# A change to a kernel

A Trainium2 kernel in raw Bass. Each change is traced through the code before it is run; then its result is given, and at the end why.

## The inputs

From the reference program:

~~~python
D_MODEL = 1024
BATCH = 1
SEQ = 256
DEPTH = 2
DEC_BATCH = 1
DEC_SEQ = 64
PAST_LEN = 512
CHUNK = 64
N_EVEN = (DEPTH + 1) // 2
N_ODD = DEPTH // 2
EPS = 1e-6
A_HEADS = 8
A_HEAD_DIM = 64
A_W = A_HEADS * A_HEAD_DIM
IDX_HEADS = 4
IDX_DIM = 64
TOPK_MAX = 256
Q_BLOCK = 64
N_BUCKETS = 32
MAX_DISTANCE = 128
B_HEADS = 4
B_KEY_DIM = 64
B_VAL_DIM = 128
B_KW = B_HEADS * B_KEY_DIM
B_VW = B_HEADS * B_VAL_DIM
B_GATE_RANK = 16
B_GATE_TAU = 16.0
C_HEADS = 8
C_HEAD_DIM = 128
C_W = C_HEADS * C_HEAD_DIM
CONV_WIDTH = 4
CONV_CH = 3 * C_W
D_FF = 2816
EVEN_SIZES = (A_W, A_W, A_W, IDX_HEADS * IDX_DIM, IDX_DIM, IDX_HEADS, B_KW, B_KW, B_VW, B_VW, B_GATE_RANK)
EVEN_IN = 3 * A_W + IDX_HEADS * IDX_DIM + IDX_DIM + IDX_HEADS + 2 * B_KW + 2 * B_VW + B_GATE_RANK
ODD_SIZES = (CONV_CH, C_W, C_HEADS, C_HEADS)
ODD_IN = CONV_CH + C_W + 2 * C_HEADS
kernel_name = 'streaming_dsa_gla_gdn_macaron_step'
~~~

The reference program's inputs, by name, type and shape:

~~~text
x_prompt: float32 [1, 256, 1024]
x_sample: float32 [1, 64, 1024]
cache_attn_k: float32 [1, 1, 512, 8, 64]
cache_attn_v: float32 [1, 1, 512, 8, 64]
cache_idx_k: float32 [1, 1, 512, 64]
state_gla: float32 [1, 1, 4, 64, 128]
state_delta: float32 [1, 1, 8, 128, 128]
state_conv: float32 [1, 1, 3, 3072]
ffn_norm: float32 [2, 2, 1024]
ffn_w_gate: float32 [2, 2, 1024, 2816]
ffn_w_up: float32 [2, 2, 1024, 2816]
ffn_w_down: float32 [2, 2, 2816, 1024]
mix_norm: float32 [2, 1024]
ev_w_in: float32 [1, 1024, 3412]
ev_q_norm: float32 [1, 64]
ev_k_norm: float32 [1, 64]
rel_bias: float32 [32, 8]
ev_gate_w2: float32 [1, 16, 256]
ev_gate_b2: float32 [1, 256]
ev_gla_norm: float32 [1, 128]
ev_w_out: float32 [1, 1024, 1024]
od_w_in: float32 [1, 1024, 4112]
od_conv_w: float32 [1, 4, 3072]
od_a_log: float32 [1, 8]
od_dt_bias: float32 [1, 8]
od_norm: float32 [1, 128]
od_w_out: float32 [1, 1024, 1024]
~~~

## The kernel

This version passes the check below. Parts that the changes do not touch are left out, as marked.

~~~python
from contextlib import ExitStack
import concourse.bass as bass
from concourse import mybir
ALU = mybir.AluOpType
ACT = mybir.ActivationFunctionType
F32 = mybir.dt.float32
F32R = mybir.dt.float32r
AX = mybir.AxisListType.X
P = 128
D = 1024
KT = D // P
TP, TS = 256, 64
T = TP + TS
# ... lines 14 to 16 left out
NCH = T // CH
# ... lines 18 to 20 left out
EPS = 1e-6
# ... lines 22 to 25 left out
A_H, A_D, A_PAIRS = 8, 64, 4
# ... lines 27 to 31 left out
C_H, C_D, C_PAIRS = 8, 128, 4
N_BUCKETS, MAX_DIST = 32, 128
# ... lines 34 to 46 left out
N_EV = 2 * len(EV_LOADS)
OD_TILES = list(range(8, 16)) + list(range(0, 8)) + list(range(16, 32))
N_OD = len(OD_TILES)
GU_FFN = [0, 22 + 14, 22 + 14 + 22, 22 + 14 + 22 + 22 + 16]
GU_EV = 22
# ... lines 52 to 57 stand in the diff
def bucket_runs():
    def bucket(rel):
        n, half = abs(rel), N_BUCKETS // 2
        exact = half // 2
        if n >= exact:
            j = max(j for j in range(half - exact + 1) if n ** exact >= exact ** exact * (MAX_DIST // exact) ** j)
            n = min(half - 1, exact + j)
        return n + (half if rel > 0 else 0)
# ... lines 66 to 73 left out
def build(nc, I, O):
    with ExitStack() as ctx:
# ... lines 76 to 79 left out
        PS = ctx.enter_context(nc.psum_tensor("PS", [P, 8 * 512], F32))
# ... lines 81 to 93 left out
        xT, _ = place("xT", KT, T)
# ... lines 95 to 102 left out
        rs, _ = place("rs", 1280)
# ... lines 104 to 110 left out
        def bank(b, n=512, at=0):
            return PS[:, b * 512 + at:b * 512 + at + n]
        def banks(b, m, n):
            return PS[:, b * 512:(b + m) * 512].rearrange("p (a c) -> p a c", a=m)[:, :, 0:n]
        def view(t, at, *dims):
            n = 1
            for d in dims:
                n *= d
            flat = t[:, at:at + n]
            if len(dims) == 1:
                return flat
            names = "abcd"[:len(dims)]
            return flat.rearrange(f"p ({' '.join(names)}) -> p {' '.join(names)}",
                                  **{n_: d for n_, d in zip(names, dims)})
        act = view(RA, 0, FT, T)
        squares = view(RA, 0, KT, T)
# ... lines 127 to 142 left out
        square = view(RB, n, T); n += T
# ... lines 144 to 193 left out
        Dm = view(RB, n, NCH, C_PAIRS, P); n += 2560
# ... lines 195 to 200 left out
        colG = view(RB, n, 2, NCH, C_PAIRS); n += 40
        egc = view(RB, n, NCH, C_PAIRS); n += 20
        ncol = view(RB, n, NCH, C_PAIRS); n += 20
        bhalf = view(RB, n, NCH, C_PAIRS); n += 20
        klc = view(RB, n, NCH, C_PAIRS); n += 20
# ... lines 206 to 209 left out
        cv = view(RB, n, 3, C_PAIRS, NCH, P); n += 24 * T
# ... lines 211 to 213 left out
        uT = view(RB, n, NCH, C_PAIRS, P); n += 2560
        At = view(RB, n, NCH, C_PAIRS, P); n += 2560
        Kl = view(RB, n, NCH, C_PAIRS, P); n += 2560
        lm_at = n
        Lm = view(RB, n, NCH, C_PAIRS, P); n += 2560
        Vb = Lm
        assert n <= high_at, n
        tT = view(RA, 0, NCH, C_PAIRS, P)
        yT = view(RA, 2560, NCH, C_PAIRS, P)
        vnew = view(RA, 5120, C_PAIRS, 2, P)
        Rr = view(RA, 6144, C_PAIRS, P)
# ... lines 225 to 236 left out
        tanh_g = view(rs, 0, 2, T)
        gated = view(rs, 640, 2, T)
# ... lines 239 to 263 left out
        sq_done, total_ready, norm_sum, norm_recip, norm_rstd, h_ready = (sem(s) for s in (
            "sq_done", "total_ready", "norm_sum", "norm_recip", "norm_rstd", "h_ready"))
        consts = sem("consts")
        params_in, x_in, caches_in, small_in, out_sem = (sem(s) for s in (
            "params_in", "x_in", "caches_in", "small_in", "out_sem"))
# ... lines 269 to 314 left out
                if DN_FFN[f] <= n < DN_FFN[f] + KT:
                    return lo_done, halves_before(f, FT + n - DN_FFN[f] + 1)
            return dn_done, n + 1
        X_FFN = [0, 16, 24, 40]
        X_EV, X_OD = 8, 32
# ... lines 320 to 326 stand in the diff
        s = {k: sem("ev_" + k) for k in names.split()}
        names = ("evac ab_in ab_pe conv th silu zero_v masks g1 g2 g_rows col_pe cols_ready row_pe "
                 "row_used dexp sq sum recip rstd kq_ready kk_pe kk_used kt_evac vt_pe "
                 "vt_evac t1 u1_pe u1_evac bm y_pe y_evac t_pe u_pe t_upd u_upd cs_pe cs_evac eg qe ks_pe r_ready "
                 "vn_pe vn_evac o_pe s_pe s_upd osq osum orecip orstd osp zt og states ds_in gexp spread")
# ... lines 332 to 334 left out
        def _(sp):
            def load_gu(n):
                if n >= 2:
                    sp.wait_ge(*gu_free(n - 2))
                for dst, src in gu_source(n):
                    sp.dma_start(dst, src).then_inc(gu_loaded[n % 2], 16)
            def load_dn(n):
                if n >= 2:
                    sp.wait_ge(*dn_free(n - 2))
                dst, src = dn_source(n)
                sp.dma_start(dst, src).then_inc(dn_loaded[n % 2], 16)
            def ffn(f, following):
                wg, wu = ffn_w(I["ffn_w_gate"], f), ffn_w(I["ffn_w_up"], f)
                with sp.Fori(1, FT // 2) as i:
                    for slot in range(2):
                        sp.wait_ge(lo_done, halves_before(f, slot - 1) + 4 * i)
                        for j, w in enumerate((wg, wu)):
                            dst = gu[:, slot, j * 1024:(j + 1) * 1024].rearrange("p (k c) -> p k c", k=KT)
                            sp.dma_start(dst, w[:, :, bass.ds(256 * i + P * slot, P)]).then_inc(gu_loaded[slot], 16)
# ... lines 354 to 359 left out
                with sp.Fori(1, KT // 2) as i:
                    for slot in range(2):
                        sp.wait_ge(lo_done, halves_before(f, FT + slot - 1) + 4 * i)
                        sp.dma_start(dn[:, slot, :].rearrange("p (k c) -> p k c", k=FT),
                                     wd[:, :, bass.ds(256 * i + P * slot, P)]).then_inc(dn_loaded[slot], 16)
# ... lines 365 to 370 stand in the diff
            sp.dma_start(ipn, I["cache_idx_k"][0, 0].rearrange("(t p) d -> p t d", p=P)).then_inc(caches_in, 16)
            sp.dma_start(Sg5,
                         I["state_gla"][0, 0].rearrange("(a b) d e -> a (b d) e", b=2).rearrange("a q e -> q a e")).then_inc(caches_in, 16)
            sp.dma_start(w2[0:B_RANK, :], I["ev_gate_w2"][0]).then_inc(caches_in, 16)
            ffn(0, GU_EV)
# ... lines 376 to 379 left out
            sp.wait_ge(gu_done, GU_EV + len(EV_LOADS))
# ... lines 381 to 385 left out
            sp.wait_ge(x_upd, X_FFN[1] + 2)
            sp.wait_ge(out_sem, 16 * 8)
            sp.dma_start(Sd[:, 1, :, :], I["state_delta"][0, 0].rearrange("h d e -> d h e")).then_inc(o["ds_in"], 16)
            ffn(2, GU_OD)
            sp.wait_ge(x_upd, X_OD + 2)
            for at, c0, width in ((0, 4 * D, 16), (16, 4 * D, 16), (32, 4 * D + C_H, C_H)):
                sp.dma_start(wab[:, :, at:at + width],
# ... lines 393 to 397 left out
            sp.wait_ge(gu_done, GU_OD + 16)
# ... lines 399 to 404 left out
        def _(pe):
            mm, tr = pe.matmul, pe.transpose
            def prologue():
                pe.wait_ge(consts, 1)
                pe.wait_ge(x_in, 32)
                for i in range(3):
                    rows = P if i < 2 else TS
                    for half in range(2):
                        for k in range(4):
                            ins = tr(bank(2 * i + half)[:, k * P:k * P + rows],
                                     xnat[0:rows, i, (4 * half + k) * P:(4 * half + k + 1) * P], ident[0:rows, 0:rows])
                        ins.then_inc(pro_pe, 1)
                pe.wait_ge(params_in, 16 * 11)
                tr(bank(6)[:, 0:54], rs[0:54, 0:P], ident[0:54, 0:54])
                tr(bank(6)[:, 54:150], rs[0:96, P:2 * P], ident[0:96, 0:96])
                tr(bank(6)[:, 150:222], rs[0:72, 2 * P:3 * P], ident[0:72, 0:72]).then_inc(pro_pe, 1)
            def norm(r):
                if r == 0:
                    pe.wait_ge(pro_evac, 7)
                    for k in range(KT):
                        if k % 2 == 0:
                            pe.wait_ge(sq_done, k // 2 + 1)
                        ins = mm(bank(6, T), ones[:, :], squares[:, k, :], start=(k == 0), stop=(k == KT - 1))
# ... lines 428 to 495 left out
            def even():
# ... lines 497 to 507 left out
                for l in range(len(EV_LOADS)):
# ... lines 509 to 514 left out
                        combine_x()
                    if l == 6:
                        raw_scores_y()
                    if l == 7:
                        combine_y()
# ... lines 520 to 527 stand in the diff
                attention()
                pe.wait_ge(s["ob_ready"], 4)
                pe.wait_ge(s["pv_evac"], 5)
                project_out(DN_EV, X_EV)
            def key_token_rows():
# ... lines 533 to 549 left out
            def combine_x():
                pe.wait_ge(s["raw_used"], 1)
                pe.wait_ge(s["dwi_ready"], 1)
# ... lines 553 to 561 left out
            def combine_y():
                pe.wait_ge(s["raw_used"], 2)
                pe.wait_ge(s["comb_used"], 1)
                weigh(4, bank(7)[CH:P, :], lambda p: rYS[:, p, 0:512])
                weigh(4, bank(4)[CH:P, 0:64], lambda p: rYS[:, p, 512:NK_S])
                weigh(1, bank(4)[0:CH, 128:256], lambda p: rY1[:, p, :], s["comb"])
            def head_sums(squared, free, n_free, done):
                pe.wait_ge(free, n_free)
                for p in range(4):
                    pe.wait_ge(squared, p + 1)
# ... lines 572 to 578 stand in the diff
            def token_rows():
                pe.wait_ge(s["ev_evac"], N_EV)
                pe.wait_ge(s["k_ready"], 4)
                pe.wait_ge(s["gate_used"], 1)
                for name, first, src, done in (("v", 0, T_V, s["vtr"]), ("k", 4, T_K, s["ktr"])):
# ... lines 584 to 589 left out
            def gla():
                pe.wait_ge(s["q_ready"], 8)
# ... lines 592 to 687 left out
                scores(4)
                turn(4)
                values(4)
            def odd():
                for l in range(16):
# ... lines 693 to 712 stand in the diff
                value_rows((4,))
                recurrence()
                pe.wait_ge(o["og"], NCH)
                project_out(DN_OD, X_OD)
            def gates():
# ... lines 718 to 730 left out
            def gate_rows(half):
                if half == 0:
                    pe.wait_ge(o["cols_ready"], 1)
                else:
                    pe.wait_ge(o["row_used"], 1)
                    pe.wait_ge(o["eg"], 1)
                for h in range(4):
                    ins = mm(bank(4 + h, T), ident[0:C_H, 4 * half + h:4 * half + h + 1].to_broadcast([C_H, P]),
                             growv(2)[0:C_H, :], start=True, stop=True)
                ins.then_inc(o["row_pe"], 1)
# ... lines 741 to 747 stand in the diff
                             start=True, stop=True)
                ins.then_inc(o["sum"], 1)
            def key_rstd(g):
                pe.wait_ge(o["rstd"], g + 1)
                if g:
                    pe.wait_ge(o["kq_ready"], g)
                for u in range(10):
                    ins = mm(PS[:, 2048 + u * P:2048 + (u + 1) * P], hcol[:, g, u:u + 1].to_broadcast([P, P]),
                             ident[:, :], start=True, stop=True)
                ins.then_inc(o["spread"], 1)
            def kview(p, c):
                return cv[:, 1, p, c, :]
            def qview(p, c):
                return cv[:, 0, p, c, :]
            def key_products():
                pe.wait_ge(o["kq_ready"], 4)
                for c in range(NCH):
# ... lines 765 to 767 left out
                    for p in range(C_PAIRS):
# ... lines 769 to 772 left out
            def first_inverse():
                for c in range(NCH):
                    pe.wait_ge(o["t1"], c + 1)
                    if c == 0:
                        pe.wait_ge(o["kt_evac"], NCH)
                    else:
                        pe.wait_ge(o["u1_evac"], c)
                    for p in range(C_PAIRS):
                        ins = tr(bank(7)[:, p * P:(p + 1) * P], tT[:, c, p, :], ident[:, :])
                    ins.then_inc(o["u1_pe"], 1)
            def double_inverse(level):
                def y(c):
# ... lines 785 to 790 left out
                    for p in range(C_PAIRS):
                        ins = mm(bank(4 + m % 2)[:, p * P:(p + 1) * P], Dm[:, c, p, :], uT[:, c, p, :], start=True, stop=True)
                    ins.then_inc(o["y_pe"], 1)
                def tu(c):
# ... lines 795 to 798 left out
                    if level < 4:
                        if m:
                            pe.wait_ge(o["t_upd"], m)
                        for p in range(C_PAIRS):
# ... lines 803 to 806 left out
                    for p in range(C_PAIRS):
                        ins = mm(bank(7)[:, p * P:(p + 1) * P], tT[:, c, p, :], yT[:, c, p, :], start=True, stop=True)
                    ins.then_inc(o["u_pe"], 1)
                if level == 0:
                    pe.wait_ge(o["u1_evac"], NCH)
# ... lines 812 to 817 left out
            def value_rows(chunks):
                for c in chunks:
# ... lines 820 to 824 left out
                    for p in range(C_PAIRS):
                        ins = tr(bank(c % 4)[:, p * P:(p + 1) * P], cv[:, 2, p, c, :], ident[:, :])
                    ins.then_inc(o["vt_pe"], 1)
            def out_sums(n_):
                pe.wait_ge(o["osq"], n_ + 1)
                for p in range(C_PAIRS):
# ... lines 831 to 833 left out
            def out_rstd(n_):
# ... lines 835 to 837 left out
                for p in range(C_PAIRS):
# ... lines 839 to 841 left out
            def recurrence():
                pe.wait_ge(o["u_upd"], 5 * NCH)
                pe.wait_ge(o["vt_evac"], NCH)
                pe.wait_ge(o["qe"], C_PAIRS)
# ... lines 846 to 848 left out
                for n_, c in enumerate(CHUNK_ORDER):
# ... lines 850 to 854 left out
                    for p in range(C_PAIRS):
# ... lines 856 to 863 left out
                    for p in range(C_PAIRS):
                        ins = mm(bank(1)[:, p * P:(p + 1) * P], uT[:, c, p, :], Rr[:, p, :], start=True, stop=True)
# ... lines 866 to 869 left out
                    for p in range(C_PAIRS):
# ... lines 871 to 877 left out
                    for p in range(C_PAIRS):
# ... lines 879 to 895 left out
            def epilogue():
                pe.wait_ge(x_upd, X_FFN[3] + 2 + KT)
                for i in range(3):
                    rows = P if i < 2 else TS
                    for half in range(2):
                        for k in range(4):
                            ins = tr(bank(2 * i + half)[0:rows, k * P:(k + 1) * P],
                                     xT[:, 4 * half + k, i * P:i * P + rows], ident[:, :])
# ... lines 904 to 914 left out
        def _(sc):
            act_ = sc.activation
            steps = [0]
            def link(ins):
                steps[0] += 1
                ins.then_inc(act_step, 1)
                sc.wait_ge(act_step, steps[0])
            def copy(out, in_, scale=1.0):
                return act_(out, in_, ACT.Copy, scale=scale)
            def prologue():
# ... lines 925 to 930 left out
                for r0, r1, at, src in rows:
                    sc.dma_start(rs[r0:r1, at:at + P], src).then_inc(params_in, 16)
                for row, name in ((C_QN, "ev_q_norm"), (C_KN, "ev_k_norm")):
                    for par in range(2):
                        sc.dma_start(rs[row:row + 1, par * A_D:(par + 1) * A_D], I[name]).then_inc(params_in, 16)
# ... lines 936 to 939 left out
                for i in range(3):
                    n_ = P if i < 2 else TS
                    for half in range(2):
                        sc.wait_ge(pro_pe, 2 * i + half + 1)
                        copy(xT[:, 4 * half:4 * half + 4, i * P:i * P + n_],
                             bank(2 * i + half).rearrange("p (k c) -> p k c", k=4)[:, :, 0:n_]).then_inc(pro_evac, 1)
                sc.wait_ge(pro_pe, 7)
                copy(cols[:, 0:222], bank(6, 222)).then_inc(pro_evac, 1)
            def root(r):
                sc.wait_ge(norm_recip, r + 1)
                act_(rstd, rstd, ACT.Sqrt).then_inc(norm_rstd, 1)
            def split_gate_up(f, slot, c, i):
# ... lines 952 to 965 left out
                for j in range(2):
                    copy(w_parts[:, slot, 0, j * 1024:(j + 1) * 1024], gu[:, slot, j * 1024:(j + 1) * 1024])\
                        .then_inc(hi_done, 1)
            def split_down(f, slot, m, i):
# ... lines 970 to 975 left out
                for j in range(2):
                    w = slice(j * FT * P // 2, (j + 1) * FT * P // 2)
                    copy(w_parts[:, slot, 0, w], dn[:, slot, w]).then_inc(hi_done, 1)
            def split_mix(n, t):
# ... lines 980 to 984 left out
                for half in range(2):
                    if t >= 2 and half == 0:
# ... lines 987 to 989 left out
                    copy(w_mix[:, j, 0, half * 512:(half + 1) * 512].rearrange("p (k c) -> p k c", k=4),
                         raw[:, 4 * half:4 * half + 4, :]).then_inc(mix_hi, 1)
            def h_high(r, h32):
                for k in range(KT):
                    sc.wait_ge(h_made, KT * (r // 3) + k + 1)
                    copy(h_hi[:, k, :], h32[:, k, :]).then_inc(h_hi_done, 1)
            def ffn(f, gain, x_base):
                def tanh(slot, c, i):
                    sc.wait_ge(scaled, FT * f + 1 + c + 2 * i)
# ... lines 999 to 1009 stand in the diff
                with sc.Fori(0, FT // 2 - 1) as i:
                    split_gate_up(f, 0, 2, i)
                    tanh(1, 1, i)
                    split_gate_up(f, 1, 3, i)
# ... lines 1014 to 1022 left out
            def even():
                split_mix(GU_EV, 0)
                split_mix(GU_EV, 1)
                for p in range(A_PAIRS):
                    sc.wait_ge(s["kct_pe"], p + 1)
                    copy(kcT[:, p, :], bank(p)).then_inc(s["kct_evac"], 1)
                sc.wait_ge(s["kct_pe"], 5)
                copy(kiT[0:IDX_D, TP:TP + PAST], bank(7)[0:IDX_D, :])
                copy(kiT[IDX_D:P, TP:TP + PAST], bank(7)[0:IDX_D, :]).then_inc(s["kct_evac"], 1)
                root(NORM_EV)
                h_high(NORM_EV, h32_even)
                for l, tiles in enumerate(EV_LOADS):
                    for j, done in ((0, gu_half), (1, gu_done)):
# ... lines 1036 to 1039 left out
                        if T_VB <= t < T_VB + 4:
                            dst = vbx[:, (t - T_VB) // 2, :, (t % 2) * CH:(t % 2 + 1) * CH]
                            copy(dst, bank(t % 4, T).rearrange("p (c t) -> p c t", t=CH)).then_inc(s["ev_evac"], 1)
                        else:
                            copy(pr[0:w, t, :], bank(t % 4, T)[0:w, :]).then_inc(s["ev_evac"], 1)
# ... lines 1045 to 1049 left out
                    if l == 5:
                        for p in range(4):
                            sc.wait_ge(s["ev_evac"], T_Q + p + 1)
                            act_(sqE[:, p, :], pr[:, T_Q + p, :], ACT.Square).then_inc(s["qsq"], 1)
# ... lines 1054 to 1059 left out
                    if l == 9:
                        sc.wait_ge(s["qsum"], 1)
                        for p in range(4):
                            act_(sqE[:, p, :], pr[:, T_K + p, :], ACT.Square).then_inc(s["ksq"], 1)
                        sc.wait_ge(s["qk_recip"], 1)
                        act_(rs[:, 0:4 * T], rs[:, 0:4 * T], ACT.Sqrt).then_inc(s["qk_rstd"], 1)
                    if l == 11:
                        sc.wait_ge(s["qk_recip"], 2)
                        act_(rs[:, 0:4 * T], rs[:, 0:4 * T], ACT.Sqrt).then_inc(s["qk_rstd"], 1)
                sc.wait_ge(s["g_neg"], 1)
                link(act_(gx2, gx2, ACT.Exp))
                act_(gx2, gx2, ACT.Ln, bias=1.0).then_inc(s["g_ln"], 1)
                for name, dst, first in (("v", vtok, 0), ("k", ktok, 4)):
                    for i in range(3):
                        n_ = P if i < 2 else TS
                        sc.wait_ge(s[name + "tr"], i + 1)
                        copy(dst[0:n_, i, :], bank(first + i)[0:n_, :]).then_inc(s[name + "tok_evac"], 1)
# ... lines 1077 to 1084 left out
                copy(vp, PS[:, 0:1280].rearrange("p (u e) -> p u e", e=P)).then_inc(s["vp_evac"], 1)
                sc.wait_ge(s["kl_pe"], 1)
                copy(kl_bd, PS[:, 1536:2816].rearrange("p (a c e) -> p a c e", a=2, e=P)).then_inc(s["kl_evac"], 1)
                sc.wait_ge(s["go_pe"], 1)
                for p in range(B_PAIRS):
                    copy(oT[:, 4 + 2 * p:6 + 2 * p, :].rearrange("p a (c t) -> p c a t", t=CH),
# ... lines 1091 to 1093 left out
                act_(sqE, oT[:, 4:8, :], ACT.Square).then_inc(s["gsq"], 1)
# ... lines 1095 to 1097 left out
                act_(rs[:, 0:4 * T], rs[:, 0:4 * T], ACT.Sqrt).then_inc(s["grstd"], 1)
# ... lines 1099 to 1104 left out
                def turned(b):
# ... lines 1106 to 1109 left out
                    for kt, bk in enumerate([[4], [5], [4, 5], [4, 5], [5, 6, 7, 0, 1]][b]):
                        w = min(P, nk - kt * P)
                        ins = copy(pT[0:w, pt_slot(b) + kt, :], bank(bk)[0:w, :])
# ... lines 1113 to 1124 left out
            def odd():
                def tile_out(t):
# ... lines 1127 to 1130 left out
                    if t < 24:
                        if t >= 4:
                            sc.wait_ge(o["conv"], t - 3)
                        copy(qp[:, t % 4, 3:259], bank(t % 4, TP))
                        copy(qp[:, t % 4, 262:326], bank(t % 4)[:, TP:T]).then_inc(o["evac"], 1)
                    else:
                        copy(zT[:, t - 24, :], bank(t % 4, T)).then_inc(o["evac"], 1)
# ... lines 1138 to 1142 left out
                def square(g):
                    sc.wait_ge(o["silu"], 4 * g + 4)
                    if g:
                        sc.wait_ge(o["sum"], g)
                    act_(sq4, group(g), ACT.Square).then_inc(o["sq"], 1)
                def root(g):
                    sc.wait_ge(o["recip"], g + 1)
                    act_(hcol[:, g, :], hcol[:, g, :], ACT.Sqrt).then_inc(o["rstd"], 1)
# ... lines 1151 to 1155 left out
                    link(act_(growv(1)[0:C_H, :], growv(1)[0:C_H, :], ACT.Exp))
                    act_(growv(1)[0:C_H, :], growv(1)[0:C_H, :], ACT.Ln, bias=1.0).then_inc(o["g2"], 1)
                for t in range(N_OD):
                    tile_out(t)
                    if t == 1:
# ... lines 1161 to 1204 stand in the diff
                        sc.wait_ge(o["y_pe"], m + 1)
                        if level:
                            sc.wait_ge(o["u_pe"], m - NCH + 1)
                        copy(yT[:, c, :, :], bank(4 + m % 2).rearrange("p (a c) -> p a c", a=4)).then_inc(o["y_evac"], 1)
                sc.wait_ge(o["bm"], 25)
                for c in range(NCH):
                    sc.wait_ge(o["vt_pe"], c + 1)
                    for p in range(C_PAIRS):
                        ins = copy(Vb[:, c, p, :], bank(c % 4)[:, p * P:(p + 1) * P], bhalf[:, c, p:p + 1])
# ... lines 1214 to 1219 left out
                for n_, c in enumerate(CHUNK_ORDER):
# ... lines 1221 to 1223 left out
                    for par in range(2):
                        h = slice(par * CH, (par + 1) * CH)
                        ins = copy(vnew[h, :, par, :], bank(1)[h, :].rearrange("p (a e) -> p a e", a=4))
# ... lines 1227 to 1231 left out
                    copy(oT[:, :, c * CH:(c + 1) * CH], bank(2).rearrange("p (h t) -> p h t", t=CH))
                    act_(sqO, bank(2), ACT.Square).then_inc(o["osq"], 1)
                root_out(NCH - 1)
                sc.wait_ge(o["cs_pe"], 1)
                copy(csr[0:6, 0:2048], PS[0:6, 0:2048])
                copy(csr[0:6, 2048:3072], PS[0:6, 3072:4096]).then_inc(o["cs_evac"], 1)
            def epilogue():
                for i in range(3):
                    n_ = P if i < 2 else TS
                    for half in range(2):
                        sc.wait_ge(pro_pe, 7 + 2 * i + half + 1)
                        copy(ytok[0:n_, i, half * 512:(half + 1) * 512], bank(2 * i + half)[0:n_, :])\
# ... lines 1244 to 1253 left out
            root(NORM_OD)
# ... lines 1255 to 1260 left out
        def _(ve):
            tt, ts, stt, cp = ve.tensor_tensor, ve.tensor_scalar, ve.scalar_tensor_tensor, ve.tensor_copy
            steps = [0]
            def link(ins):
                steps[0] += 1
                ins.then_inc(dve_step, 1)
                ve.wait_ge(dve_step, steps[0])
            def mean_square_recip(r):
                ve.wait_ge(norm_sum, r + 1)
                link(ts(rstd, bank(6, T), 1.0 / D, EPS, ALU.mult, ALU.add))
                ve.reciprocal(rstd, rstd).then_inc(norm_recip, 1)
                ve.wait_ge(norm_rstd, r + 1)
            def norm(r, gain, h32, h_lo_):
                mean_square_recip(r)
                for k in range(KT + 1):
                    if k < KT:
                        stt(h32[:, k, :], xT[:, k, :], cols[:, gain + k:gain + k + 1], rstd, ALU.mult, ALU.mult)\
# ... lines 1278 to 1282 left out
            def split(f, raw, slot, c, i):
                for j in range(2):
                    half = raw[:, slot, j * raw.shape[2] // 2:(j + 1) * raw.shape[2] // 2]
                    w = slice(j * raw.shape[2] // 2, (j + 1) * raw.shape[2] // 2)
                    ve.wait_ge(hi_done, halves_before(f, c) + 1 + j + 4 * i)
                    tt(w_parts[:, slot, 1, w], half, w_parts[:, slot, 0, w].bitcast(F32), ALU.subtract).then_inc(lo_done, 1)
            def ffn(f, gain):
                act_hi_32 = act_hi[:, :].bitcast(F32)
                mids = (2 * FT + KT) * f
                def activate(slot, c, i):
# ... lines 1293 to 1297 left out
                    stt(gated[:, slot, :], tanh_g[:, slot, :], 1.0, gated[:, slot, :], ALU.add, ALU.mult)\
# ... lines 1299 to 1307 left out
                def residual(slot, m, i):
# ... lines 1309 to 1312 left out
                    stt(xm, tanh_g[:, slot, :], 0.25, xm, ALU.mult, ALU.add).then_inc(x_upd, 1)
                xf = xT[:, :, :].rearrange("p k t -> p (k t)")
                for k in range(KT):
                    ve.wait_ge(h_hi_done, KT * NORM_FFN[f] + k + 1)
                    stt(h_lo[:, k, :], xT[:, k, :], cols[:, gain + k:gain + k + 1], h_hi[:, k, :].bitcast(F32),
# ... lines 1318 to 1338 left out
            def residual(base_dn):
                for m in range(KT):
                    ve.wait_ge((dn_half, dn_done)[m % 2], half_count(base_dn, m))
                    tt(xT[:, m, :], bank(4 + m % 2, T), xT[:, m, :], ALU.add).then_inc(x_upd, 1)
# ... lines 1343 to 1346 left out
            def even():
# ... lines 1348 to 1370 left out
                tt(dwi, istk.unsqueeze(1).to_broadcast([P, 10, CH]),
                   wcol.rearrange("p c a -> p (c a)").unsqueeze(2).to_broadcast([P, 10, CH]), ALU.mult)\
                    .then_inc(s["dwi_ready"], 1)
# ... lines 1374 to 1377 left out
                def penalty(pen, work):
                    ts(pen[0:CH, :], work, TAKEN, -BIG, ALU.not_equal, ALU.mult)
                    return ts(pen[CH:P, :], work, TAKEN, -BIG, ALU.not_equal, ALU.mult)
# ... lines 1381 to 1384 left out
                cp(workX[0:CH, 0:192], bank(7)[0:CH, 0:192]).then_inc(s["comb_used"], 1)
                ve.wait_ge(s["comb_used"], 1)
# ... lines 1387 to 1390 left out
                cp(workY[CH:P, 0:512], bank(7)[CH:P, :])
                cp(workY[CH:P, 512:NK_S], bank(4)[CH:P, 0:64])
                cp(workY[0:CH, 0:128], bank(4)[0:CH, 128:256]).then_inc(s["comb_used"], 1)
                ve.wait_ge(s["comb_used"], 2)
                take8(workY, TOP_P // 8)
# ... lines 1396 to 1402 stand in the diff
                take8(workY, left // 2)
                ve.wait_ge(s["qk_rstd"], 1)
                ve.wait_ge(s["zero"], 2)
                for p in range(A_PAIRS):
                    for par in range(2):
                        h = slice(par * A_D, (par + 1) * A_D)
                        ins = stt(qbd[h, :, p, par * CH:(par + 1) * CH],
                                  pr[h, T_Q + p, :].rearrange("p (c t) -> p c t", t=CH), cols[h, C_QN:C_QN + 1],
                                  rs[h, p * T:(p + 1) * T].rearrange("p (c t) -> p c t", t=CH), ALU.mult, ALU.mult)
                        ins.then_inc(s["q_ready"], 1)
                ve.wait_ge(s["q_ready"], 8)
                head_rstd(s["ksum"], 2)
                take8(workY, left - left // 2)
                link(penalty(penS, workY[CH:P, :]))
                ve.wait_ge(s["qk_rstd"], 2)
                for p in range(A_PAIRS):
                    stt(pr[:, T_K + p, :], pr[:, T_K + p, :], cols[:, C_KN:C_KN + 1], rs[:, p * T:(p + 1) * T],
                        ALU.mult, ALU.mult).then_inc(s["k_ready"], 1)
                ve.wait_ge(s["gate_pe"], 1)
                for j in range(2):
                    ins = ts(gx[:, j, :], bank(4 + j, T), cols[:, C_B2 + j:C_B2 + j + 1], None, ALU.add)
                ins.then_inc(s["gate_used"], 1)
                ve.wait_ge(s["gate_used"], 1)
                stt(gx2, gx, -1.0, gx, ALU.mult, ALU.min).then_inc(s["g_neg"], 1)
                ve.wait_ge(s["g_ln"], 1)
                link(stt(gx, gx, 0.0, gx2, ALU.min, ALU.subtract))
                for p in range(B_PAIRS):
                    for c in range(NCH):
                        w = slice(c * CH, (c + 1) * CH)
                        ins = ve.tensor_tensor_scan(gB[:, p, w], ones[:, 0:CH], gx[:, p, w], 0.0, ALU.mult, ALU.add)
# ... lines 1433 to 1460 left out
                for c in (4, 0, 1, 2, 3):
                    src, dst = (5, 6) if c == 4 else (c, c + 1)
                    for p in range(B_PAIRS):
                        u = p * NCH + c
                        ins = stt(Sg(dst)[:, p, :], Sg(src)[:, p, :], es[:, p, c:c + 1], PS[:, u * P:(u + 1) * P],
                                  ALU.mult, ALU.add)
# ... lines 1467 to 1470 left out
                link(ts(view(rs, 0, 4, T), banks(0, 4, T), 1.0 / B_V, EPS, ALU.mult, ALU.add))
                ve.reciprocal(rs[:, 0:4 * T], rs[:, 0:4 * T]).then_inc(s["grecip"], 1)
# ... lines 1473 to 1475 left out
                stt(th, th, 1.0, pr[:, T_RB:T_RB + 4, :].rearrange("p a b -> p (a b)"), ALU.add, ALU.mult)
                link(stt(oT[:, 4:8, :], oT[:, 4:8, :], cols[:, C_GLA:C_GLA + 1], view(rs, 0, 4, T), ALU.mult, ALU.mult))
# ... lines 1478 to 1480 left out
                def logits(b):
# ... lines 1482 to 1488 left out
                    if b < 4:
# ... lines 1490 to 1492 left out
                        ins = stt(L, src, A_D ** -0.5, biasT[:, :, k0:NK_S], ALU.mult, ALU.add)
                    else:
                        nk = NK_S
                        stt(L[:, :, 0:512], PS[:, 0:2048].rearrange("p (a c) -> p a c", a=4), A_D ** -0.5,
                            biasT[:, :, 0:512], ALU.mult, ALU.add)
                        ins = stt(L[:, :, 512:NK_S], bank(4, 256).rearrange("p (a c) -> p a c", a=4), A_D ** -0.5,
                                  biasT[:, :, 512:NK_S], ALU.mult, ALU.add)
                    ins.then_inc(s["l_done"], 1)
                    ve.wait_ge(s["l_done"], b + 1)
                    if b:
                        pen = (None, pen1, pen2, pen3, penS)[b]
                        link(tt(L, L, pen.unsqueeze(1).to_broadcast([P, A_PAIRS, nk]), ALU.add))
                    link(ve.tensor_reduce(mx[:, b, 0, :], L, AX, ALU.max))
                    ts(mx[:, b, 1, :], mx[:, b, 0, :], -1.0, None, ALU.mult).then_inc(s["nmx"], 1)
# ... lines 1507 to 1512 left out
                def heads_out(b):
                    ve.wait_ge(s["pv_pe"], b + 1)
                    for par in range(2):
                        h = slice(par * A_D, (par + 1) * A_D)
# ... lines 1517 to 1538 left out
            def odd():
# ... lines 1540 to 1543 left out
                ts(g[3], bank(4, T)[32:32 + C_H, :], -80.0, -1.0, ALU.max, ALU.mult)
                link(ts(g[0], bank(4, T)[0:C_H, :], cols[0:C_H, 223:224], None, ALU.add))
                stt(g[1], g[0], -1.0, g[0], ALU.mult, ALU.min).then_inc(o["g1"], 1)
                ve.wait_ge(o["g2"], 1)
                link(ts(g[3], g[3], 1.0, None, ALU.add))
                ve.reciprocal(g[3], g[3])
                link(stt(g[0], g[0], 0.0, g[1], ALU.max, ALU.add))
                link(ts(g[0], g[0], cols[0:C_H, 224:225], -1.0, ALU.mult, ALU.mult))
                for c in range(NCH):
                    w = slice(c * CH, (c + 1) * CH)
                    ins = ve.tensor_tensor_scan(g[2][:, w], ones[0:C_H, 0:CH], g[0][:, w], 0.0, ALU.mult, ALU.add)
                ins.then_inc(o["g_rows"], 1)
                def conv(t):
# ... lines 1557 to 1563 left out
                    link(ts(c_, buf[:, 0:323], cols[:, C_CONV + tile_:C_CONV + tile_ + 1], None, ALU.mult))
                    for j in range(1, 4):
                        at = C_CONV + 24 * j + tile_
                        ins = stt(c_, buf[:, j:j + 323], cols[:, at:at + 1], c_, ALU.mult, ALU.add)
# ... lines 1568 to 1570 left out
                def silu(t):
# ... lines 1572 to 1574 left out
                    for c0, c1, at in ((0, 4, 0), (4, 5, TP + 3)):
                        ins = stt(dst[:, c0:c1, :], th2[:, t % 2, at:at + CH * (c1 - c0)].rearrange("p (c t) -> p c t", t=CH),
                                  1.0, cring[:, t % 4, at:at + CH * (c1 - c0)].rearrange("p (c t) -> p c t", t=CH),
                                  ALU.add, ALU.mult)
                    ins.then_inc(o["silu"], 1)
                def columns():
                    ve.wait_ge(o["col_pe"], 1)
                    for par in range(2):
                        ins = cp(colG[par * CH:(par + 1) * CH, :, :, :].rearrange("p w c a -> p (w c) a"),
                                 bank(6, 80)[0:CH, :].rearrange("p (u h) -> p u h", h=8)[:, :, par:8:2])
                    ins.then_inc(o["cols_ready"], 1)
# ... lines 1586 to 1592 stand in the diff
                       banks(4, 4, T).rearrange("p h (c t) -> p h c t", t=CH)[:, :, :, CH - 1])
                    for pp in range(2):
                        p = 2 * half + pp
                        for c in range(NCH):
                            row = banks(4 + 2 * pp, 2, T)[:, :, c * CH:(c + 1) * CH]
                            for dst, mask in ((At, maskI), (Dm, maskS)):
                                ins = stt(dst[:, c, p, :].rearrange("p (a t) -> p a t", a=2), row, colG[:, 0, c, p:p + 1],
                                          mask.rearrange("p (a t) -> p a t", a=2), ALU.subtract, ALU.add)
                    if half == 1:
# ... lines 1602 to 1606 left out
                    ins.then_inc(o["row_used"], 1)
                def head_rstd(g_):
                    ve.wait_ge(o["sum"], g_ + 1)
                    link(ts(hcol[:, g_, :], bank(7)[:, 10 * g_:10 * g_ + 10], 0.25, EPS, ALU.mult, ALU.add))
                    ve.reciprocal(hcol[:, g_, :], hcol[:, g_, :]).then_inc(o["recip"], 1)
                def unit_heads(g_):
                    ve.wait_ge(o["spread"], g_ + 1)
                    scale = 0.5 if g_ < 2 else 0.5 * C_D ** -0.5
                    c_ = group(g_)
                    stt(c_, c_, scale, PS[:, 2048:2048 + 4 * T], ALU.mult, ALU.mult).then_inc(o["kq_ready"], 1)
                    ve.wait_ge(o["kq_ready"], g_ + 1)
                for t in range(24):
# ... lines 1619 to 1646 stand in the diff
                for c in range(NCH):
                    ve.wait_ge(o["kk_pe"], c + 1)
                    for p in range(C_PAIRS):
                        ins = stt(Lm[:, c, p, :], bank(4)[:, p * P:(p + 1) * P], colG[:, 1, c, p:p + 1], Dm[:, c, p, :],
                                  ALU.mult, ALU.mult)
# ... lines 1652 to 1654 left out
                ve.wait_ge(o["eg"], 2)
                for p in range(C_PAIRS):
                    c_ = cv[:, 0, p, :, :].rearrange("p c (a t) -> p c a t", a=2)
                    tt(c_, c_, expG[:, 2 * p:2 * p + 2, :].rearrange("p a (c t) -> p c a t", t=CH), ALU.mult)\
                        .then_inc(o["qe"], 1)
                for c in range(NCH):
                    ve.wait_ge(o["kk_used"], 2 * NCH)
                    link(tt(tT[:, c, :, :], Lm[:, c, :, :], lev[:, 0:1, :].to_broadcast([P, C_PAIRS, P]), ALU.mult))
                    tt(tT[:, c, :, :], ident[:, :].unsqueeze(1).to_broadcast([P, C_PAIRS, P]), tT[:, c, :, :],
                       ALU.subtract).then_inc(o["t1"], 1)
                for level in range(5):
                    for c in range(NCH):
                        m = level * NCH + c
                        ve.wait_ge(o["u_pe"], m + 1)
                        if level == 0:
                            ve.wait_ge(o["t1"], NCH)
                            ve.wait_ge(o["u1_evac"], NCH)
# ... lines 1672 to 1675 left out
                        tt(uT[:, c, :, :], uT[:, c, :, :], bank(7).rearrange("p (a c) -> p a c", a=4), ALU.subtract)\
                            .then_inc(o["u_upd"], 1)
                def out_norm(n_):
                    ve.wait_ge(o["osum"], n_ + 1)
                    link(ts(ocol[:, n_, :], bank(7)[:, 4 * n_:4 * n_ + 4], 1.0 / C_D, EPS, ALU.mult, ALU.add))
# ... lines 1681 to 1688 left out
                for n_, c in enumerate(CHUNK_ORDER):
# ... lines 1690 to 1693 left out
                    for p in range(C_PAIRS):
                        ins = stt(Rr[:, p, :], bank(0)[:, p * P:(p + 1) * P], ncol[:, c, p:p + 1], Vb[:, c, p, :],
                                  ALU.mult, ALU.add)
# ... lines 1697 to 1702 left out
                    for h in range(C_H):
                        ins = stt(state_after(c)[:, h, :], state_before(c)[:, h, :], es8[:, h, c:c + 1],
                                  bank(3 + h // 4)[:, (h % 4) * P:(h % 4 + 1) * P], ALU.mult, ALU.add)
                    ins.then_inc(o["s_upd"], 1)
                    if n_ == 0:
                        ve.wait_ge(o["zt"], 1)
                        link(stt(zth, zth, 1.0, zT, ALU.add, ALU.mult))
# ... lines 1710 to 1727 left out
        def _(po):
            steps = [0]
            def link(ins):
                steps[0] += 1
                ins.then_inc(pool_step, 1)
                po.wait_ge(pool_step, steps[0])
# ... lines 1734 to 1763 left out
            def squares_of(r, x_base):
                for k in range(KT):
                    po.wait_ge(x_upd, x_base - KT + k + 3)
                    if k:
                        link(po.tensor_tensor(square, xT[:, k, :], xT[:, k, :], ALU.mult))
                        ins = po.tensor_tensor(total, total, square, ALU.add)
                    else:
                        ins = po.tensor_tensor(total, xT[:, k, :], xT[:, k, :], ALU.mult)
# ... lines 1772 to 1774 left out
            def split_mix(n, t):
                j = t % 2
                raw = gu[:, n % 2, :].rearrange("p (k c) -> p k c", k=KT)[:, :, j * P:(j + 1) * P]
                for half in range(2):
                    w = slice(half * 512, (half + 1) * 512)
                    po.wait_ge(mix_hi, mix_halves(n) + 2 * j + half + 1)
                    po.tensor_tensor(w_mix[:, j, 1, w].rearrange("p (k c) -> p k c", k=4),
                                     raw[:, 4 * half:4 * half + 4, :],
# ... lines 1783 to 1837 left out
            for level in range(5):
                for c in range(NCH):
# ... lines 1840 to 1844 left out
                    po.tensor_tensor(Dm[:, c, :, :], Lm[:, c, :, :],
                                     lev[:, level + 1:level + 2, :].to_broadcast([P, C_PAIRS, P]), ALU.mult)\
# ... lines 1847 to 1879 left out
~~~

## The check

Each version is built for the chip and then run in the instruction-level simulator with its race detector on. The run must end, and the outputs must be finite and agree with the reference within bounds. A version can fail by a data race, a semaphore race, a deadlock, NaN or inf, wrong values, a read of memory that it has not written, or a refusal by the build. The simulator fills memory that was never written with NaN and refuses most reads of bytes that still belong to an earlier tile.

## Change 1, to the kernel above

~~~diff
--- before.py
+++ after.py
@@ -52,6 +52,7 @@
 GU_OD = 80
 DN_FFN = [0, 12, 20, 32]
 DN_EV, DN_OD = 8, 28
+SUMS_AFTER, RSTD_AFTER = (6, 7, 9, 10), (8, 9, 11, 12)
 CHUNK_ORDER = (0, 4, 1, 2, 3)
 N_GU = 118
 N_DN = 40
@@ -320,7 +321,7 @@
         NORM_FFN = [0, 2, 3, 5]
         NORM_EV, NORM_OD = 1, 4
         names = ("ev_evac kct_pe kct_evac kw_pe kw_evac idx_prep raw raw_used comb "
-                 "comb_used dwi_ready qsq ksq qsum ksum qk_recip qk_rstd q_ready k_ready gate_pe gate_used g_neg "
+                 "comb_used qk_read dwi_ready qsq ksq qsum ksum qk_recip qk_rstd q_ready k_ready gate_pe gate_used g_neg "
                  "g_ln g_args g_exps bds_ready zero ktr ktok_evac vtr vtok_evac ga_pe abd_ready vp_pe vp_evac "
                  "kl_pe kl_evac su_pe sg_ready go_pe go_evac gsq gsum grecip grstd sil_t ob_ready qk_pe l_done nmx "
                  "exps_done p_ready pt_pe pt_evac pv_pe pv_evac bias_out bias_in")
@@ -365,6 +366,7 @@
             sp.dma_start(xnat[:, 0:2, :], I["x_prompt"][0].rearrange("(i p) d -> p i d", p=P)).then_inc(x_in, 16)
             sp.dma_start(xnat[0:TS, 2, :], I["x_sample"][0]).then_inc(x_in, 16)
             load_gu(0)
+            sp.wait_ge(params_in, 16 * 11)
             load_gu(1)
             sp.dma_start(kcn, I["cache_attn_k"][0, 0].rearrange("(t p) h d -> p t (h d)", p=P)).then_inc(caches_in, 16)
             sp.dma_start(vcache, I["cache_attn_v"][0, 0].rearrange("(t p) h d -> p t (h d)", p=P)).then_inc(caches_in, 16)
@@ -520,8 +522,8 @@
                     if l == 8:
                         head_sums(s["qsq"], s["comb_used"], 2, s["qsum"])
                     if l == 9:
-                        head_sums(s["ksq"], s["qk_recip"], 1, s["ksum"])
-                    if l == 10:
+                        head_sums(s["ksq"], s["qk_read"], 1, s["ksum"])
+                    if l == 12:
                         gate()
                 token_rows()
                 gla()
@@ -572,7 +574,7 @@
                     ins = mm(bank(4 + p, T), halves[:, :], sqE[:, p, :], start=True, stop=True)
                 ins.then_inc(done, 1)
             def gate():
-                pe.wait_ge(s["qk_recip"], 2)
+                pe.wait_ge(s["qk_read"], 2)
                 for j in range(2):
                     ins = mm(bank(4 + j, T), w2[0:B_RANK, j * P:(j + 1) * P], pr[0:B_RANK, T_AB, :], start=True, stop=True)
                 ins.then_inc(s["gate_pe"], 1)
@@ -693,20 +695,19 @@
                     project_in(GU_OD + l, 2 * l, h_lo_odd, o["evac"])
                     if l == 0:
                         gates()
-                    if l == 1:
+                    if l == 2:
                         gate_columns()
-                    if l == 2:
+                    if l == 3:
                         gate_rows(0)
-                    if l == 3:
+                    if l == 5:
                         gate_rows(1)
-                    if l in (5, 6, 8, 9):
-                        key_sums((5, 6, 8, 9).index(l))
-                    if l in (7, 8, 10, 11):
-                        key_rstd((7, 8, 10, 11).index(l))
-                    if l == 12:
+                    if l in SUMS_AFTER:
+                        key_sums(SUMS_AFTER.index(l))
+                    if l in RSTD_AFTER:
+                        key_rstd(RSTD_AFTER.index(l))
+                    if l == 13:
                         key_products()
-                    if l == 14:
-                        first_inverse()
+                first_inverse()
                 value_rows(range(4))
                 for level in range(5):
                     double_inverse(level)
@@ -741,7 +742,8 @@
             def key_sums(g):
                 if g == 0:
                     pe.wait_ge(o["row_used"], 2)
-                    pe.wait_ge(o["eg"], 2)
+                else:
+                    pe.wait_ge(o["recip"], g)
                 pe.wait_ge(o["sq"], g + 1)
                 for u in range(10):
                     ins = mm(bank(7)[:, 10 * g + u:10 * g + u + 1], sq4[:, u * P:(u + 1) * P], ones[:, 0:1],
@@ -999,11 +1001,12 @@
                     act_(tanh_g[:, slot, :], gated[:, slot, :], ACT.Tanh, scale=0.5).then_inc(tanh_done, 1)
                 if f == 0:
                     sc.wait_ge(pro_evac, 7)
-                    for j in range(4):
-                        act_(squares[:, 2 * j:2 * j + 2, :], xT[:, 2 * j:2 * j + 2, :], ACT.Square).then_inc(sq_done, 1)
                 sc.wait_ge(x_upd, x_base + 2)
                 for k in range(KT):
                     copy(h_hi[:, k, :], xT[:, k, :], cols[:, gain + k:gain + k + 1]).then_inc(h_hi_done, 1)
+                if f == 0:
+                    for j in range(4):
+                        act_(squares[:, 2 * j:2 * j + 2, :], xT[:, 2 * j:2 * j + 2, :], ACT.Square).then_inc(sq_done, 1)
                 split_gate_up(f, 1, 1, 0)
                 root(NORM_FFN[f])
                 tanh(0, 0, 0)
@@ -1161,44 +1164,33 @@
                         gates()
                     if t and t <= 24:
                         silu_tanh(t - 1)
-                    if t == 3:
+                    if t == 6:
                         sc.wait_ge(o["cols_ready"], 1)
                         act_(egc, colG[:, 0, :, :], ACT.Exp).then_inc(o["gexp"], 1)
-                    if t in (6, 8):
-                        half = t // 2 - 3
+                    if t in (8, 12):
+                        half = t // 4 - 2
                         sc.wait_ge(o["row_pe"], half + 1)
                         act_(expG[:, 4 * half:4 * half + 4, :], banks(4, 4, T), ACT.Exp).then_inc(o["eg"], 1)
-                    if t == 9:
+                    if t == 14:
                         sc.wait_ge(o["row_used"], 2)
                         act_(es8, gl, ACT.Exp)
                         act_(klc, klc, ACT.Exp)
                         act_(Dm, Dm, ACT.Exp, scale=-1.0)
                         act_(At, At, ACT.Exp).then_inc(o["dexp"], 1)
-                    if t == 11:
-                        square(0)
-                    if t == 13:
-                        root(0)
-                        square(1)
-                    if t == 15:
-                        root(1)
-                    if t == 17:
-                        square(2)
-                    if t == 19:
-                        root(2)
-                        square(3)
-                    if t == 21:
-                        root(3)
-                    if t == 25:
+                    if t in (9, 14, 16, 20):
+                        square((9, 14, 16, 20).index(t))
+                    if t in (15, 17, 21, 23):
+                        root((15, 17, 21, 23).index(t))
+                    if t == 27:
                         for c in range(NCH):
                             sc.wait_ge(o["kk_pe"], c + 1)
                             for p in range(C_PAIRS):
                                 ins = copy(Kl[:, c, p, :], bank(6)[:, p * P:(p + 1) * P], klc[:, c, p:p + 1])
                             ins.then_inc(o["kt_evac"], 1)
-                    if t == 29:
-                        sc.wait_ge(o["qe"], C_PAIRS)
-                        for c in range(NCH):
-                            sc.wait_ge(o["u1_pe"], c + 1)
-                            copy(uT[:, c, :, :], bank(7).rearrange("p (a c) -> p a c", a=4)).then_inc(o["u1_evac"], 1)
+                sc.wait_ge(o["qe"], C_PAIRS)
+                for c in range(NCH):
+                    sc.wait_ge(o["u1_pe"], c + 1)
+                    copy(uT[:, c, :, :], bank(7).rearrange("p (a c) -> p a c", a=4)).then_inc(o["u1_evac"], 1)
                 for level in range(5):
                     for c in range(NCH):
                         m = level * NCH + c
@@ -1396,7 +1388,8 @@
                 penalty(pen1, workY[0:CH, 0:128])
                 def head_rstd(summed, n_):
                     ve.wait_ge(summed, 1)
-                    link(ts(view(rs, 0, 4, T), banks(4, 4, T), 1.0 / A_D, EPS, ALU.mult, ALU.add))
+                    ts(view(rs, 0, 4, T), banks(4, 4, T), 1.0 / A_D, EPS, ALU.mult, ALU.add).then_inc(s["qk_read"], 1)
+                    ve.wait_ge(s["qk_read"], n_)
                     ve.reciprocal(rs[:, 0:4 * T], rs[:, 0:4 * T]).then_inc(s["qk_recip"], 1)
                 left = TOP_S // 8 - TOP_P // 8
                 head_rstd(s["qsum"], 1)
@@ -1586,7 +1579,7 @@
                     ve.wait_ge(o["cols_ready"], 1)
                     ts(bhalf, colG[:, 1, :, :], 0.5, None, ALU.mult)
                 def differences(half):
-                    ve.wait_ge(o["row_pe"], half + 1)
+                    ve.wait_ge(o["eg"], half + 1)
                     if half == 0:
                         ve.wait_ge(o["masks"], 1)
                     cp(gl[:, 4 * half:4 * half + 4, :],
@@ -1619,28 +1612,18 @@
                     conv(t)
                     if t:
                         silu(t - 1)
-                    if t == 2:
+                    if t == 5:
                         columns()
-                    if t == 4:
+                    if t == 8:
                         differences(0)
-                    if t == 6:
+                    if t == 12:
                         differences(1)
-                    if t == 12:
-                        head_rstd(0)
-                    if t == 14:
-                        head_rstd(1)
-                    if t == 16:
-                        unit_heads(0)
-                    if t == 18:
-                        unit_heads(1)
-                        head_rstd(2)
-                    if t == 20:
-                        head_rstd(3)
-                    if t == 22:
-                        unit_heads(2)
-                    if t == 23:
-                        unit_heads(3)
+                    if t in (14, 16, 20, 22):
+                        head_rstd((14, 16, 20, 22).index(t))
+                    if t in (18, 20, 23):
+                        unit_heads((18, 20, 23).index(t))
                 silu(23)
+                unit_heads(3)
                 ve.wait_ge(o["gexp"], 1)
                 stt(ncol, egc, -1.0, colG[:, 1, :, :], ALU.mult, ALU.mult)
                 ve.wait_ge(o["dexp"], 1)
~~~

### Trace

1. The hunks, in order.
   - Constants: `SUMS_AFTER`, `RSTD_AFTER`.
   - Names: semaphore `qk_read`.
   - SP: a wait for `params_in` 176 before `load_gu(1)`.
   - PE even: the k sums and `gate()` wait on `qk_read`; the gate moves from l 10 to l 12 (banks 4, 5).
   - PE odd: gate columns, rows, key sums, spreads, key products and first inverse move later.
   - `key_sums`: `eg` 2 is dropped, `recip` g added for g>0 (bank 7).
   - ACT ffn: the `squares` of f 0 go behind the `h_hi` copies.
   - ACT odd: new trip numbers for the exps, squares, roots and `Kl`; the `uT` copies go behind the loop.
   - DVE even: `qk_read` replaces `link`.
   - DVE odd: `differences` waits on `eg`, and the trips move.

2. SP wait. Can it block? PE already does `pe.wait_ge(params_in, 16 * 11)`. ACT issues those transfers in its prologue; the printed issue lines have no wait on SP in front of them. `load_gu(0)` and the x loads precede the new wait. A full multiple of 16 is the wait that the Trainium skill's DMA page asks for.

3. ACT ffn. Is xT or any input unready for the moved squares? `sc.wait_ge(pro_evac, 7)` still precedes both groups. Between the old and new place stand `x_upd` 2 and eight copies to `h_hi`. The initial two `x_upd` increments are in left-out lines; nothing printed makes them depend on `sq_done`. PE's `norm(0)` still waits `sq_done` k//2+1, four increments for eight k. `squares` and `act` both start at RA 0, but an activation needs rstd, which follows `norm_sum`, after PE has read the squares. `root(NORM_FFN[0])` is still behind the squares on ACT. No cycle appears.

4. `qk_read`. The name is added to the string that builds `s`. DVE: `ts(view(rs, 0, 4, T), banks(4, 4, T), ...).then_inc(s["qk_read"], 1)`, then wait n_. First call: 0 to 1, wait 1; second: 2, wait 2. The reciprocal reads rs only after the scale has completed. PE's k sums overwrite banks 4 to 7 only after the read has completed, so the bank is free even though the reciprocal is still running on rs. The second call overwrites rs after `qk_rstd` 1 and `q_ready` 8.

5. Gate at l 12. Does trip 12 exist? `GU_FFN[1]` is 22 + 14 and `GU_EV` is 22, so there are 14 loads and l runs to 13. While PE goes through l 10 to 12, ACT at l 11 waits `qk_recip` 2, which DVE reaches from `ksum` (PE l 9) and not from the gate. DVE's `gate_pe` wait comes after `k_ready`. `token_rows` waits `gate_used`. No circle.

6. Odd, gate part. PE trip l yields tiles 2l, 2l+1 before its side work.
   - l 2: columns. DVE t 5 needs tile 5, from l 2; `cols_ready` becomes 1.
   - l 3: rows(0), waits `cols_ready`.
   - ACT t 6: needs tile 6, projected at l 3 before that wait.
   - ACT t 8: needs l 4, after rows(0); reads banks 4 to 7, `eg` 1.
   - DVE t 8: `ve.wait_ge(o["eg"], half + 1)`, then reads the banks, `row_used` 1. The two readers can no longer meet in one bank.
   - l 5: rows(1), waits `row_used` 1 and `eg` 1, both reachable with tile 8.
   - ACT t 12 and DVE t 12 repeat with tile 12 from l 6: `eg` 2, `row_used` 2.
   The dropped `eg` 2 in `key_sums` is implied, since `row_used` 2 now follows `eg` 2.

7. Odd, sums and spreads.
   - l 6: sums(0), `row_used` 2 and `sq` 1 (ACT t 9, silu 4).
   - l 7: sums(1), `recip` 1 from DVE t 14 and `sq` 2 from ACT t 14; both need tile 14, projected at l 7 before the wait.
   - l 8: spread(0), `rstd` 1 from ACT t 15, tile 15 from l 7.
   - l 9: sums(2), `recip` 2 (DVE t 16), `sq` 3 (ACT t 16); then spread(1), `rstd` 2 (ACT t 17), `kq_ready` 1 (DVE t 18, tile 18 from l 9).
   - l 10: sums(3), `recip` 3 (DVE t 20, head_rstd before unit_heads), `sq` 4 (ACT t 20).
   - l 11: spread(2), `rstd` 3 (ACT t 21), `kq_ready` 2 (DVE t 20).
   - l 12: spread(3), `rstd` 4 (ACT t 23 from DVE t 22), `kq_ready` 3 (DVE t 23).
   - l 13: products, `kq_ready` 4 from `unit_heads(3)` behind `silu(23)`, which needs tanh at ACT t 24, tile 24 from l 12.
   Every wait is fed by a tile already projected.

8. Banks in that part. Sums use 40 columns of bank 7. Does PE write it while DVE reads? `pe.wait_ge(o["recip"], g)` puts each later sum after the earlier read. Spreads use columns 2048 to 3327, banks 4, 5 and half of 6, and bank 7 starts at 3584; reuse waits `kq_ready` g. `key_products` waits `kq_ready` 4.

9. Tail. ACT t 27 needs tile 27, projected at l 13 before the products, and `kk_pe`. PE l 14 and 15 need evacuations through tile 27, which ACT reaches. `first_inverse` waits `t1` and `kt_evac` 5; ACT drains tiles 28 to 31 first, then waits `qe` and `u1_pe`. `double_inverse(0)` still waits `u1_evac`. The left-out lines 765 to 767 hold the bank reuse inside the products; they are untouched.

10. Anything moved earlier? `square(0)` goes from ACT t 11, behind ACT's own `row_used` 2 wait, to t 9 in front of it. It writes `sq4`. If `sq4` shared bytes with `growv(2)`, which PE reads in rows(1) at l 5, that would be a race. The placements of `sq4` and `growv` are left out; no printed line shows an overlap. The later squares keep `o["sum"]` g, so `sq4` is not rewritten under PE. The suspicion stays unproved and cannot carry a verdict.

11. Weighing. The orders close on paper and no cycle was found. The riskiest new access is PE's early overwrite of banks 4 to 7, closed by `ve.wait_ge(s["qk_read"], n_)` with PE's matching waits; the early write of `sq4` is the remaining uncertainty, and a data race would be the likeliest failure. The forecast is a pass.

Verdict before the run: it passes the check (chance of passing: 66 in 100).

### Result

The version passed the check.

## Why change 1 passed

A near version failed with a data race:

~~~text
PsumBankConflict: PSUM bank conflict (core 0): DVE READ(PS) and the earlier Activation READ(PS) both use PSUM bank 4, partitions 0-31, and nothing orders them: the earlier instruction is Activation instruction #528 and engine DVE is only synchronized with Activation instructions through #527.
Prior Instruction I-6486 : ACT Activation wait:S[od_row_pe]>=1 out=[dt.float32@RB_54_set+11544:[[29300, 128], [1, 1280]]] in=[dt.float32@PS_set+2048:[[4096, 128], [512, 4], [1, 320]], 0, 1, 0] func=ActivationFunctionType.Exp  update:S[od_eg]++1
[cut]
~~~

From that version to this one:

~~~diff
--- before.py
+++ after.py
@@ -742,5 +742,7 @@
             def key_sums(g):
                 if g == 0:
-                    pe.wait_ge(o["cols_ready"], 1)
+                    pe.wait_ge(o["row_used"], 2)
+                else:
+                    pe.wait_ge(o["recip"], g)
                 pe.wait_ge(o["sq"], g + 1)
                 for u in range(10):
@@ -750,8 +752,5 @@
             def key_rstd(g):
                 pe.wait_ge(o["rstd"], g + 1)
-                if g == 0:
-                    pe.wait_ge(o["row_used"], 2)
-                    pe.wait_ge(o["eg"], 2)
-                else:
+                if g:
                     pe.wait_ge(o["kq_ready"], g)
                 for u in range(10):
@@ -1183,5 +1182,5 @@
                     if t in (15, 17, 21, 23):
                         root((15, 17, 21, 23).index(t))
-                    if t == 28:
+                    if t == 27:
                         for c in range(NCH):
                             sc.wait_ge(o["kk_pe"], c + 1)
@@ -1581,5 +1580,5 @@
                     ts(bhalf, colG[:, 1, :, :], 0.5, None, ALU.mult)
                 def differences(half):
-                    ve.wait_ge(o["row_pe"], half + 1)
+                    ve.wait_ge(o["eg"], half + 1)
                     if half == 0:
                         ve.wait_ge(o["masks"], 1)
~~~

The tightest place is banks 4 to 7 between `gate_rows` and their two readers. ACT reads them with `act_(expG[:, 4 * half:4 * half + 4, :], banks(4, 4, T), ACT.Exp).then_inc(o["eg"], 1)`, and DVE reads them in `differences`. Both now run in the same trip, 8 for half 0 and 12 for half 1.

This version has `ve.wait_ge(o["eg"], half + 1)`, so DVE starts only after the exp has completed. `eg` follows `row_pe` on ACT, so PE's write is covered too.

The near version had `ve.wait_ge(o["row_pe"], half + 1)`. Its message names I-6486, an ACT Exp with `wait:S[od_row_pe]>=1` and `update:S[od_eg]++1`, reading PS from +2048 as four by 320. It met a DVE read of bank 4, with DVE ordered only through ACT #527 while the exp is #528. The message does not name the DVE instruction; it is likely the `cp(gl[...])` of half 0.

The deciding rule is in the message and in the Trainium skill's PSUM page: two engines may not use one bank and quadrant at once, two reads included.

Before change 1, half 0 was read at DVE trip 4 and ACT trip 6. The protection there was likely the conv order behind `silu_tanh(t - 1)`, whose body is not printed.

On a chip. No chip run of this version is shown, and a pass in the simulator leaves that open.

The trace in hindsight. The forecast was right. Step 6 decided it: it quotes the `eg` wait and concludes "The two readers can no longer meet in one bank", which is the pair in the near run. It also shows why `eg` 2 could leave `key_sums`: `row_used` 2 now follows it.

One attribution is off: step 11 says that `ve.wait_ge(s["qk_read"], n_)` helps to close PE's overwrite, but that wait only holds DVE's own reciprocal; the increment on the `ts` and PE's waits on `qk_read` hold the overwrite. Step 11 also ranks the `qk_read` overwrite of banks 4 to 7 as riskiest, while the near version broke where this version has the `eg` wait.

Step 10 left the placement of `sq4` open because those lines are left out; the pass settles that no race was reported there. Step 3 on the first two `x_upd` increments and step 9 on bank reuse inside the products also rested on left-out lines, and the run shows no hang or conflict from them.

To carry over. When a change moves two readers of one PSUM bank on different engines into the same trip, check that one waits for the other's completion; both waiting for the TensorE write leaves the two reads unordered.
